# A change to a kernel

A Trainium2 kernel in raw Bass. Each change is traced through the code before it is run; then its result is given, and at the end why.

## The inputs

From the reference program:

~~~python
D_MODEL = 1024
BATCH = 1
SEQ = 512
DEPTH = 1
CHUNK = 64
RET_HEADS = 4
RET_QK_DIM = 256
RET_V_DIM = 256
RET_QK = RET_HEADS * RET_QK_DIM
RET_V = RET_HEADS * RET_V_DIM
POOL_WINDOWS = (2, 4, 8, 16)
POOL_GROUPS = 4
POOL_GROUP_DIM = 256
POOL_WIDTH = POOL_GROUPS * POOL_GROUP_DIM
N_BRANCH = 2
IN_WIDTH = 2 * RET_QK + 2 * RET_V + POOL_WIDTH + N_BRANCH * D_MODEL
D_FF = 2816
ROPE_BASE = 10000.0
NORM_EPS = 1e-6
FFN_RES_WEIGHT = 0.5
D_MIX = D_MODEL
D_CONV = D_MIX // 2
CONV_GROUPS = 8
CONV_GROUP_DIM = D_CONV // CONV_GROUPS
CONV_WIDTH = 3
GDN_HEADS = 4
GDN_HEAD_DIM = (D_MIX - D_CONV) // GDN_HEADS
GDN_WIDTH = GDN_HEADS * GDN_HEAD_DIM
GDN_CONV_WIDTH = 4
GDN_CHUNK = 64
D_IN_PROJ = 3 * D_CONV + 4 * GDN_WIDTH + 2 * GDN_HEADS
_drawn_inputs = setup_inputs
def setup_inputs(seed=0):
    out = dict(first_inputs(seed))
    for name, value in second_inputs(seed + 1).items():
        if name != "x":
            out[name + "_2"] = value
    return out
def setup_inputs(seed=0):
    import zlib
    import numpy as np
    out = dict(_drawn_inputs(seed))
    spreads = {}
    factors = {'norm_ffn1': 3.792,
     'norm_mix': 2.679,
     'gate_bias': 8.0,
     'pool_scale': 4.948,
     'norm_ffn2': 5.662,
     'gdn_dt_bias_2': 64.0,
     'gdn_out_norm_2': 3.844,
     'ffn2_norm_2': 3.477,
     'gdn_A_log_2': 8.0}
    for name, (base, spread) in spreads.items():
        noise = np.random.default_rng([zlib.crc32(name.encode()), seed]).standard_normal(out[name].shape)
        drawn = base * np.exp(spread * noise) if base else spread * noise
        out[name] = __import__('jax').numpy.asarray(drawn.astype(out[name].dtype))
    for name, factor in factors.items():
        out[name] = (out[name] * factor).astype(out[name].dtype)
    return out
~~~

## The kernel

This version passes the check below. Parts that the changes do not touch are left out, as marked.

~~~python
from contextlib import ExitStack
import numpy as np
import concourse.bass as bass
from concourse import mybir
F32 = mybir.dt.float32
F32R = mybir.dt.float32r
ALU = mybir.AluOpType
ACT = mybir.ActivationFunctionType
P = 128
S = 512
D = 1024
KD = D // P
FF = 2816
KF = FF // P
EPS = 1e-6
NT = S // P
HEADS = 4
DK = 256
# ... lines 19 to 21 left out
SLOTS = 4
LIMIT = 211968
LEAD = 2
TILES = 8
# ... lines 26 to 29 left out
FIRST, NB = {}, 0
# ... lines 31 to 33 left out
OUT0, _n = {}, 0
for _name, _count in PHASES:
    OUT0[_name] = _n
# ... lines 37 to 103 left out
RING = {job: int(bank) for job, bank in zip([job for job in PE_ORDER if job[0] in BANKED and job not in
                                             [("ab", (part,)) for part in range(1, 4)]], BANKS)}
VEC = {}
NV = 0
for _name, _n2 in [("norm_ffn1", 8), ("norm_mix", 8), ("gate_bias", 16), ("pool_scale", 8), ("norm_ffn2", 8),
                   ("norm_final", 8), ("ffn1_norm_2", 8), ("mix_norm_2", 8), ("conv_short_w_2", 12),
                   ("conv_out_norm_2", 4), ("gdn_conv_w_2", 48), ("gdn_out_norm_2", 1), ("ffn2_norm_2", 8),
                   ("final_norm_2", 8), ("A_log", 4), ("dt_bias", 4), ("w_ab", 64)]:
    VEC[_name] = NV
    NV += _n2
C_ONES, C_IDENT, C_EPS, C_ONE, C_EDGE = 0, 128, 256, 257, 258
NC0 = C_EDGE + 4 * PADP
C_COS, C_SIN, C_DECAY = 0, S, 2 * S
NC1 = 6 * S
C_TRI, C_STRICT, C_LEVEL = 0, 128, 256
# ... lines 119 to 124 stand in the diff
        def sbuf_at(name, offset, shape, dt=F32):
            with ExitStack() as c:
                if offset:
                    c.enter_context(nc.sbuf_tensor(name + "_below", [P, offset // 4], F32))
                t = c.enter_context(nc.sbuf_tensor(name, [P] + list(shape), dt))
            size = 4 * int(np.prod(shape))
            top[0] = max(top[0], offset + size)
            return t, offset + (size + 31) // 32 * 32
        def sem(name):
            return ctx.enter_context(nc.semaphore(name))
# ... lines 135 to 138 left out
        w_raw, _ = sbuf_at("w_raw", at, [SLOTS, TILES * P])
        w_lo, at = sbuf_at("w_lo", at, [SLOTS, TILES * P], F32R)
        w_hi, at = sbuf_at("w_hi", at, [SLOTS, TILES * P], F32R)
        square, at = sbuf_at("square", at, [2, S])
        sumsq, at = sbuf_at("sumsq", at, [S])
        ident_r, at = sbuf_at("ident_r", at, [P], F32R)
        root, at = sbuf_at("root", at, [8])
        inv, at = sbuf_at("inv", at, [8])
        rstd, at = sbuf_at("rstd", at, [S])
# ... lines 148 to 152 left out
        hid_hi, a = sbuf_at("hid_hi", arena, [KF, S], F32R)
        hid_lo, a = sbuf_at("hid_lo", a, [KF, S], F32R)
# ... lines 155 to 162 left out
        pooled_hi, half = sbuf_at("pooled_hi", arena, [KD, S], F32R)
        pooled_lo, b = sbuf_at("pooled_lo", half, [KD, S], F32R)
        merged1, half = sbuf_at("merged1", arena, [KD, S])
# ... lines 166 to 209 left out
        acc = [ctx.enter_context(nc.psum_tensor(f"acc{i}", [P, S], F32)) for i in range(4)]
        sums = ctx.enter_context(nc.psum_tensor("sums", [P, S], F32))
        mixb = [ctx.enter_context(nc.psum_tensor(f"mixb{i}", [P, S], F32)) for i in range(3)]
        ones, ident = cst[:, C_ONES:C_ONES + P], cst[:, C_IDENT:C_IDENT + P]
        eps, one = cst[:, C_EPS:C_EPS + 1], cst[:, C_ONE:C_ONE + 1]
        def vcol(name, j, n=1):
            return vec[:, VEC[name] + j:VEC[name] + j + n]
# ... lines 217 to 236 left out
        loaded = [sem(f"loaded{i}") for i in range(SLOTS)]
        hi_split = sem("hi_split")
        lo_split = sem("lo_split")
        block_done = sem("block_done")
        drained = sem("drained")
        sq_done = sem("sq_done")
        sq_summed = sem("sq_summed")
# ... lines 244 to 247 left out
        summed = sem("summed")
        rooted = sem("rooted")
# ... lines 250 to 258 left out
        hid_done = sem("hid_done")
# ... lines 260 to 277 left out
        weighted = sem("weighted")
        av_done = sem("av_done")
        ret_copied = sem("ret_copied")
        ret_normed = sem("ret_normed")
        ret_gated = sem("ret_gated")
        merged_sum = sem("merged_sum")
# ... lines 284 to 289 stand in the diff
        ab_copied = sem("ab_copied")
        ab_ready = sem("ab_ready")
        ab_act = sem("ab_act")
        g_cum = sem("g_cum")
        conv_done = sem("conv_done")
        conv_sig = sem("conv_sig")
# ... lines 296 to 351 left out
        def counter(engine, semaphore):
            count = [0]
            def step(instruction):
                count[0] += 1
                instruction.then_inc(semaphore, 1)
                engine.wait_ge(semaphore, count[0])
# ... lines 358 to 368 stand in the diff
                ("ffn2_norm_2", "mix2_out", 1.0), (None, "ffn3_out", 0.5)]
        FFN_NORM = [0, 2, 3, 5]
        block = ctx.enter_context(nc.Block())
        @block.sync
        def _(sp):
            sp.dma_start(vec[:, :], vectors).then_inc(tables_loaded, 16)
            sp.dma_start(w_raw[:, 0, :], weights[0]).then_inc(loaded[0], 16)
            for i in range(4):
                sp.dma_start(h[:, 2 * i:2 * i + 2, :], x_t[:, 2 * i:2 * i + 2, :]).then_inc(x_loaded[i], 16)
            for i in range(1, 4):
                sp.dma_start(w_raw[:, i, :], weights[i]).then_inc(loaded[i], 16)
                if i == 1:
                    sp.dma_start(cst[:, :], const0).then_inc(cst_loaded, 16)
            with sp.Fori(1, NB // SLOTS) as turn:
# ... lines 383 to 392 stand in the diff
                w = slice(j * P, (j + 1) * P)
                pe.matmul(bank, w_hi[:, slot, w], hi, start=start, stop=False)
                pe.matmul(bank, w_hi[:, slot, w], lo, start=False, stop=False)
                return pe.matmul(bank, w_lo[:, slot, w], hi, start=False, stop=stop)
            def take_block(n):
                pe.wait_ge(lo_split, n + 1)
            def take_bank(a):
                if a >= 4:
                    pe.wait_ge(drained, a - 3)
            def dense(n, a, hi, lo, middle=None, tiles=None):
                take_block(n)
                take_bank(a)
                for k in range(KD):
                    if tiles:
                        pe.wait_ge(tiles, k + 1)
                    last = product(n % SLOTS, k, acc[a % 4][:, :], hi[:, k, :], lo[:, k, :], k == 0, k == KD - 1)
                    if k == 3 and middle:
                        middle()
                last.then_inc(block_done, 1)
            def norm_sum(name, sources, wait, value):
                pe.wait_ge(wait, value)
                if SUM[name]:
                    pe.wait_ge(rooted, SUM[name])
                for i, source in enumerate(sources):
                    last = pe.matmul(sums[:, :], ones, source, start=i == 0, stop=i == len(sources) - 1)
                last.then_inc(summed, 1)
            def token_sums(name):
                pe.wait_ge(rooted, SUM[name])
                for t in range(NT):
                    last = pe.matmul(sums[:, t:t + 1], sumsq[:, t * P:(t + 1) * P], ones[:, 0:1], start=True, stop=True)
                last.then_inc(summed, 1)
            def ffn(f):
                first, out0 = FIRST[f"ffn{f}_in"], OUT0[f"ffn{f}_in"]
                r = FFN_NORM[f]
                for k in range(KD):
                    pe.wait_ge(x_done, KD * r + k + 1)
                    if k == 0:
                        take_block(first)
                        take_bank(out0)
                    last = product(0, k, acc[0][:, :], x_hi[:, k, :], x_lo[:, k, :], k == 0, k == KD - 1)
                last.then_inc(block_done, 1)
                if f:
                    norm_sum(f"norm{r}", [sumsq[:, :]], sq_summed, KD * (r + 1))
                dense(first + 1, out0 + 1, x_hi, x_lo)
                if f == 0:
                    pe.wait_ge(cst_loaded, 16)
                    pe.wait_ge(odd_summed, KD // 2)
                    norm_sum("norm0", [sumsq[:, :], sumsq2[:, :]], sq_summed, KD)
                if f == 2:
                    norm_sum("norm3b", [sumsq2[:, :]], sq2_summed, KD)
                dense(first + 2, out0 + 2, x_hi, x_lo)
                dense(first + 3, out0 + 3, x_hi, x_lo)
                with pe.Fori(1, 2 * KF // SLOTS) as i:
                    for b in range(SLOTS):
                        pe.wait_ge(lo_split, SLOTS * i + (first + b + 1))
                        pe.wait_ge(drained, SLOTS * i + (out0 + b - 3))
                        for k in range(KD):
# ... lines 450 to 467 stand in the diff
                    if kind == "gate":
                        if phase == "ret_up" and m == 0:
                            tail = f"ret{HEADS - 1}"
                            dense(first, out0, x_hi, x_lo, middle=lambda: norm_sum(
                                tail, [square[:, 0, :], square[:, 1, :]], ret_copied, 2 * HEADS))
                        else:
                            dense(first + j, out0 + j, x_hi, x_lo)
                    else:
                        if m == 0 and phase == "pool_up":
                            pe.wait_ge(drained, OUT0["pool_mix"] + 8)
                        dense(first + j, out0 + j, hi, lo, tiles=mix_done if m == 0 and phase == "ret_up" else None)
            emptied = {}
            ring = [acc[2], acc[3]] + mixb
            def take(job, semaphore, value):
# ... lines 482 to 484 left out
                elif at < 2:
                    pe.wait_ge(drained, OUT0["gdn"])
                emptied[at] = (semaphore, value)
                return ring[at]
            def piece(i):
                j, k = i // KD, i % KD
                n, a = FIRST["gdn"], OUT0["gdn"]
# ... lines 492 to 506 left out
                if k == KD - 1:
                    last.then_inc(block_done, 1)
# ... lines 509 to 514 left out
            def ab(part):
# ... lines 516 to 519 left out
                pe.wait_ge(x_done, KD * 4 + 2 * part + 2)
# ... lines 521 to 530 left out
            def cum(i):
# ... lines 532 to 535 left out
                pe.matmul(bank[:, 16:32], ones, sm("g"), start=True, stop=True).then_inc(ab_done, 1)
            def k_sum(hd):
                if hd == 0:
                    pe.wait_ge(rooted, SUM["tok4"] + 1)
                pe.wait_ge(l2_sq, hd + 1)
                for t in range(NT):
                    col = HEADS * t + hd
# ... lines 543 to 545 left out
            def q_sum(hd):
# ... lines 547 to 549 left out
                for t in range(NT):
                    col = 16 + HEADS * t + hd
# ... lines 552 to 676 left out
            def conv_spread(i):
                bank = take(("cspread", (i,)), c_normed, i + 1)
                pe.wait_ge(inverted, i + 1)
                for t in range(NT):
                    for g in range(2):
                        half = slice(64 * g, 64 * g + 64)
# ... lines 683 to 705 left out
            def values(half):
                n, a = FIRST[("v", "v2")[half]], OUT0[("v", "v2")[half]]
                for part in range(4):
# ... lines 709 to 721 left out
                    last.then_inc(block_done, 1)
# ... lines 723 to 727 left out
            for g in range(4):
# ... lines 729 to 735 left out
                last.then_inc(block_done, 1)
            gated_mix("pool_up", mix_hi, mix_lo)
            n, a = FIRST["heads"], OUT0["heads"]
            for hd in range(HEADS):
# ... lines 740 to 762 left out
                for e in range(2):
# ... lines 764 to 767 left out
                    col = hd * DK + e * P
# ... lines 769 to 775 left out
            for m, ks in [(0, range(KD - 1)), (1, range(KD - 1)), (0, range(KD - 1, KD)),
# ... lines 777 to 780 left out
                for k in ks:
                    if m == 0:
                        pe.wait_ge(merged_done, k + 1)
                    last = product((n + m) % SLOTS, k, acc[(a + m) % 4][:, :], merged_hi[:, k, :], merged_lo[:, k, :],
                                   k == 0, k == KD - 1)
                if ks[-1] == KD - 1:
                    last.then_inc(block_done, 1)
# ... lines 788 to 791 left out
            n, a = FIRST["mix2_out"], OUT0["mix2_out"]
            for m in range(KD):
# ... lines 794 to 799 left out
                else:
                    take_bank(a + m)
                for i in range(HEADS):
                    if m == 0:
                        pe.wait_ge(o_split, NT)
                    last = product((n + m // 2) % SLOTS, 4 * (m % 2) + i, acc[(a + m) % 4][:, :], gdn_hi[:, i, :],
# ... lines 806 to 812 stand in the diff
                if n < NB:
                    slot = n % SLOTS
                    act.wait_ge(loaded[slot], 16 * (n // SLOTS + 1))
                    act.activation(w_hi[:, slot, :], w_raw[:, slot, :], ACT.Copy).then_inc(hi_split, 1)
            def split_in_loop(b, turn):
                slot = b % SLOTS
                act.wait_ge(loaded[slot], 16 * turn + 16 * (b // SLOTS + 1))
                act.activation(w_hi[:, slot, :], w_raw[:, slot, :], ACT.Copy).then_inc(hi_split, 1)
            def residual(r, m):
                gain, phase, _ = NORM[r]
                act.wait_ge(drained, OUT0[phase] + m + 1)
                i = KD * r + m
                if i >= 2:
                    act.wait_ge(sq_summed, i - 1)
                act.activation(square[:, m % 2, :], h[:, m, :], ACT.Square).then_inc(sq_done, 1)
                if r == 3:
                    act.wait_ge(chained, m + 1)
                    if m >= 2:
                        act.wait_ge(sq2_summed, m - 1)
# ... lines 832 to 837 stand in the diff
            def ffn(f):
                first, out0 = FIRST[f"ffn{f}_in"], OUT0[f"ffn{f}_in"]
                def half_pair(b, i, turn, u):
                    if isinstance(i, int):
                        split(first + SLOTS * i + b + LEAD)
                    else:
                        split_in_loop(b + LEAD, turn)
                def turn_of(i):
                    q0 = 2 * i
                    turn = i + first // SLOTS
                    for u in range(2):
                        half_pair(2 * u, i, turn, u)
                        act.wait_ge(drained, 2 * q0 + (out0 + 2 * u + 1))
                        act.activation(f_sig[:, u, :], f_gate[:, u, :], ACT.Sigmoid).then_inc(f_sig_done, 1)
                        half_pair(2 * u + 1, i, turn, u)
                        act.wait_ge(drained, 2 * q0 + (out0 + 2 * u + 2))
                        act.activation(hid_hi[:, q0 + u, :], f_hid[:, u, :], ACT.Copy).then_inc(hid_hi_done, 1)
                r = FFN_NORM[f]
                split(first + LEAD)
                take_root(f"norm{r}", 1.0 / D, r_one[:, :] if f == 2 else rstd[:, :])
                split(first + 1 + LEAD)
                if f == 2:
                    act.wait_ge(h_chain, 1)
                    act.activation(rstd[:, :], rstd[:, :], ACT.Sqrt, scale=1.0 / D, bias=eps).then_inc(rooted, 1)
                split(first + 2 + LEAD)
                for u in range(2):
                    act.wait_ge(drained, out0 + 2 * u + 1)
                    act.activation(f_sig[:, u, :], f_gate[:, u, :], ACT.Sigmoid).then_inc(f_sig_done, 1)
                    if u:
                        split(first + 2 * u + 1 + LEAD)
                    act.wait_ge(drained, out0 + 2 * u + 2)
                    act.activation(hid_hi[:, u, :], f_hid[:, u, :], ACT.Copy).then_inc(hid_hi_done, 1)
                with act.Fori(1, 2 * KF // SLOTS) as i:
                    turn_of(i)
                first, r = FIRST[f"ffn{f}_out"], [1, 3, 4, 6][f]
# ... lines 873 to 879 stand in the diff
                for j, (kind, m) in enumerate(GATED):
                    split(first + j + LEAD)
                    if kind == "gate":
                        if phase == "ret_up" and m == 0:
                            ret_tail_root(HEADS - 1)
                        act.wait_ge(drained, out0 + j + 1)
                        act.activation(m_sig[:, m % 2, :], m_tmp[:, m % 2, :], ACT.Sigmoid,
                                       bias=vcol("gate_bias", KD * branch + m)).then_inc(m_sig_done, 1)
                        if phase == "ret_up" and m == 0:
                            ret_tail_split(HEADS - 1)
                    elif phase == "ret_up":
                        act.wait_ge(merged_sum, m + 1)
                        act.activation(merged_hi[:, m, :], merged1[:, m, :], ACT.Copy).then_inc(merged_hi_done, 1)
            def ret_tail_root(hd):
                take_root(f"ret{hd}", 1.0 / DK, sumsq[:, :])
            def ret_tail_split(hd):
                for e in range(2):
                    act.wait_ge(ret_gated, 2 * hd + e + 1)
                    act.activation(mix_hi[:, 2 * hd + e, :], r_raw[:, e, :], ACT.Copy).then_inc(mix_hi_done, 1)
            split(0)
            act.wait_ge(tables_loaded, 16)
            for m in range(KD):
                act.wait_ge(x_loaded[m // 2], 16)
                act.activation(x_hi[:, m, :], h[:, m, :], ACT.Copy, scale=vcol("norm_ffn1", m)).then_inc(x_hi_done, 1)
            split(1)
            for m in range(0, KD, 2):
                if m >= 4:
                    act.wait_ge(sq_summed, m - 2)
                act.activation(square[:, m // 2 % 2, :], h[:, m, :], ACT.Square).then_inc(sq_done, 2)
                if m >= 4:
                    act.wait_ge(odd_summed, m // 2 - 1)
                act.activation(square2[:, m // 2 % 2, :], h[:, m + 1, :], ACT.Square).then_inc(odd_done, 1)
            act.wait_ge(cst_loaded, 16)
            act.activation(ident_r[:, :], ident, ACT.Copy).then_inc(ident_done, 1)
            ffn(0)
            n, a = FIRST["pool_in"], OUT0["pool_in"]
            def pooled_split(j):
                act.wait_ge(pool_out_done, j + 1)
                act.activation(pooled_hi[:, j, :], p_out[:, j % 2, :], ACT.Copy).then_inc(pooled_hi_done, 1)
# ... lines 919 to 927 left out
            for g in range(4):
                split(n + g + LEAD)
                act.wait_ge(block_done, n + g + 1)
                for m in range(2):
                    j = 2 * g + m
                    act.activation(mix_hi[:, j, :], acc[(a + j) % 4][:, :], ACT.Copy,
                                   scale=vcol("pool_scale", j)).then_inc(mix_hi_done, 1)
            gated_mix("pool_up", 0)
            n, a = FIRST["heads"], OUT0["heads"]
            for hd in range(HEADS):
# ... lines 938 to 950 left out
                for e in range(2):
# ... lines 952 to 956 left out
                    act.activation(square[:, e, :], bank[:, :], ACT.Square).then_inc(ret_copied, 1)
# ... lines 958 to 975 left out
            def ab_copy(i):
                act.wait_ge(ab_done, 1)
                act.activation(c_gate[0:8, 0, :], ring[RING["ab", (0,)]][0:8, :], ACT.Copy).then_inc(ab_copied, 1)
# ... lines 979 to 995 left out
            def sigmoid(s):
# ... lines 997 to 1003 left out
                else:
                    act.wait_ge(conv_done, CONV.index(name) + 1)
                    source = c_acc[:, CONV.index(name) % 2, :]
                act.activation(c_sig[:, s % 2, :], source, ACT.Sigmoid).then_inc(conv_sig, 1)
            def square_k(hd):
# ... lines 1009 to 1011 left out
                act.activation(square[:, hd % 2, :], k_t[:, hd, :], ACT.Square).then_inc(l2_sq, 1)
            def square_q(hd):
                act.wait_ge(l2_summed, HEADS + hd - 1)
                act.wait_ge(silu_done, SILU_OF[f"q{hd}"] + 1)
                act.activation(square[:, hd % 2, :], q_t[:, hd, :], ACT.Square).then_inc(l2_sq, 1)
            def key_root(i):
                act.wait_ge(l2_summed, HEADS)
                act.activation(sm("nk"), sums[:, 0:16], ACT.Sqrt, bias=eps).then_inc(k_rooted, 1)
            def key_copy(hd):
                act.wait_ge(k_turned, hd + 1)
                act.activation(k_tk[:, :, hd, :], bank_of("turnk", hd)[:, 0:NT - 1, :], ACT.Copy).then_inc(k_copied, 1)
# ... lines 1023 to 1025 left out
            def lower_copy(c):
                act.wait_ge(l_turned, c + 1)
                act.activation(chunk(lower_t, c), bank_of("turnl", c), ACT.Copy).then_inc(lt_copied, 1)
            def x_copy(c, k):
                act.wait_ge(x_turned[c], k + 1)
                act.activation(chunk(lower_x, c), bank_of("turnx", c, k), ACT.Copy).then_inc(x_copied[c], 1)
            def new_copy(c):
                act.wait_ge(vn_done, c + 1)
                act.activation(v_tk[:, c, :, :], bank_of("vn", c), ACT.Copy).then_inc(vn_copied, 1)
            def query_scale(c):
# ... lines 1036 to 1038 left out
                for hd in range(HEADS):
                    last = act.activation(chunk(lower_x, c)[:, hd, :], bank[:, hd, :], ACT.Copy,
                                          scale=sm("e_cum")[:, 4 * c + hd:4 * c + hd + 1])
# ... lines 1042 to 1048 left out
            def out_root(c):
                act.wait_ge(om_done, c + 1)
                m = sm("msq")[:, 4 * c:4 * c + 4]
                act.activation(m, m, ACT.Sqrt).then_inc(o_rooted, 1)
            def out_hi(c):
                act.wait_ge(o_gated, c + 1)
                act.activation(chunk(gdn_hi, c), chunk(z_t, c), ACT.Copy).then_inc(o_hi, 1)
            def conv_square(i):
                act.wait_ge(l2_summed, min(2 * HEADS, 2 * HEADS - 1 + i))
                if i >= 2:
                    act.wait_ge(summed, SUM[f"conv{i - 2}"] + 1)
                act.wait_ge(drained, a + BLOCKS.index(f"b{i}") + 1)
                act.activation(square[:, i % 2, :], c_y[:, i % 2, :], ACT.Square).then_inc(c_sq, 1)
            def conv_root(i):
                act.wait_ge(c_mean, i + 1)
                act.activation(root[:, 0:8], root[:, 0:8], ACT.Sqrt).then_inc(rooted, 1)
            def first_tap(ci):
                name = CONV[ci]
                act.wait_ge(drained, a + BLOCKS.index(name) + 1)
                if ci >= 2:
                    act.wait_ge(silu_done, SILU_OF[CONV[ci - 2]] + 1)
                act.activation(c_acc[:, ci % 2, :], c_raw[:, ci % 2, 1:1 + S], ACT.Copy,
                               scale=vcol("gdn_conv_w_2", HEADS * "qkv".index(name[0]) + int(name[1]))).then_inc(tap_done, 1)
            def conv_first_tap(i):
                act.wait_ge(drained, a + BLOCKS.index(f"h{i}") + 1)
                act.wait_ge(silu_done, max(ALL_OF[kind] for kind in "kqv"))
                if i >= 2:
                    act.wait_ge(drained, a + BLOCKS.index(f"b{i - 2}") + 1)
                act.activation(c_acc[:, i % 2, :], c_raw[:, i % 2, 2:2 + S], ACT.Copy,
                               scale=vcol("conv_short_w_2", i)).then_inc(c_tap_done, 1)
            def conv_hi(i):
# ... lines 1080 to 1083 left out
                act.activation(final_hi[:, i, :], c_y[:, i % 2, :], ACT.Copy).then_inc(c_hi, 1)
# ... lines 1085 to 1092 left out
            n, a = FIRST["mix2_out"], OUT0["mix2_out"]
            for m in range(KD):
                i = KD * 5 + m
                act.wait_ge(drained, a + m + 1)
                act.activation(x_hi[:, m, :], h[:, m, :], ACT.Copy, scale=vcol("ffn2_norm_2", m)).then_inc(x_hi_done, 1)
                act.wait_ge(sq_summed, i - 1)
                act.activation(square[:, m % 2, :], h[:, m, :], ACT.Square).then_inc(sq_done, 1)
# ... lines 1100 to 1106 stand in the diff
            def split(n):
                if n < NB:
                    slot = n % SLOTS
                    dve.wait_ge(hi_split, n + 1)
                    dve.tensor_tensor(w_lo[:, slot, :], w_raw[:, slot, :], w_hi[:, slot, :].bitcast(F32),
                                      ALU.subtract).then_inc(lo_split, 1)
            def residual(r, m):
                gain, phase, scale = NORM[r]
                if phase:
                    a = OUT0[phase] + m
                    first = FIRST[phase]
                    dve.wait_ge(block_done, first + (3 * m + 3 if phase.startswith("ffn") else m + 1))
                    if r == 4 and m == 0:
                        dve.wait_ge(h_final, KD)
                    dve.scalar_tensor_tensor(h[:, m, :], acc[a % 4][:, :], scale, h[:, m, :], ALU.mult,
                                             ALU.add).then_inc(drained, 1)
                if r == 3:
                    dve.wait_ge(sq_done, KD * r + m + 1)
                    dve.tensor_scalar(h[:, m, :], h[:, m, :], vcol("norm_final", m), None,
                                      ALU.mult).then_inc(chained, 1)
                if gain:
# ... lines 1128 to 1133 stand in the diff
                dve.wait_ge(normed, WIDE[name] + 1)
            def token_inverse(name):
                dve.wait_ge(rooted, SUM[name] + 1)
                step(dve.reciprocal(rtok[:, 0:4], root[:, 0:4]))
            def ffn(f):
                first, out0 = FIRST[f"ffn{f}_in"], OUT0[f"ffn{f}_in"]
# ... lines 1140 to 1142 left out
                invert_root(f"norm{r}", r_one[:, :] if f == 2 else rstd[:, :])
                if f == 2:
                    dve.wait_ge(summed, SUM["norm3b"] + 1)
                    step(dve.tensor_tensor(rstd[:, :], sums[:, :], r_one[:, :], ALU.mult))
                    dve.tensor_tensor(rstd[:, :], rstd[:, :], r_one[:, :], ALU.mult).then_inc(h_chain, 1)
                    invert_root("norm3b", rstd[:, :])
                    step(dve.tensor_tensor(rstd[:, :], rstd[:, :], r_one[:, :], ALU.mult))
                for u in range(2):
                    dve.wait_ge(block_done, first + 2 * u + 1)
                    dve.tensor_tensor(f_gate[:, u, :], acc[2 * u][:, :], rstd[:, :], ALU.mult).then_inc(drained, 1)
                    split(first + u + 2 + LEAD)
                    dve.wait_ge(block_done, first + 2 * u + 2)
                    dve.wait_ge(f_mul_done, KF * f + u + 1)
                    dve.tensor_tensor(f_hid[:, u, :], acc[2 * u + 1][:, :], f_mul[:, u, :],
                                      ALU.mult).then_inc(drained, 1)
                with dve.Fori(1, 2 * KF // SLOTS) as i:
                    for u in range(2):
                        for b in (2 * u, 2 * u + 1):
                            slot = (b + LEAD) % SLOTS
                            dve.wait_ge(hi_split, SLOTS * i + (first + b + LEAD + 1))
                            dve.tensor_tensor(w_lo[:, slot, :], w_raw[:, slot, :], w_hi[:, slot, :].bitcast(F32),
                                              ALU.subtract).then_inc(lo_split, 1)
                            dve.wait_ge(block_done, SLOTS * i + (first + b + 1))
                            if b % 2 == 0:
                                dve.tensor_tensor(f_gate[:, u, :], acc[b][:, :], rstd[:, :],
                                                  ALU.mult).then_inc(drained, 1)
                            else:
                                dve.wait_ge(f_mul_done, 2 * i + (KF * f + u + 1))
                                dve.tensor_tensor(f_hid[:, u, :], acc[b][:, :], f_mul[:, u, :],
                                                  ALU.mult).then_inc(drained, 1)
                first, r = FIRST[f"ffn{f}_out"], [1, 3, 4, 6][f]
# ... lines 1174 to 1180 stand in the diff
                    split(first + j + LEAD)
                    if phase == "ret_up" and j == 0:
                        ret_tail_inverse(HEADS - 1)
                    dve.wait_ge(block_done, first + j + 1)
                    bank = acc[(out0 + j) % 4][:, :]
                    if kind == "gate":
# ... lines 1187 to 1190 left out
                        dve.tensor_tensor(m_tmp[:, m % 2, :], bank, rstd[:, :], ALU.mult).then_inc(drained, 1)
# ... lines 1192 to 1198 left out
                    else:
                        dve.tensor_tensor(m_tmp[:, m % 2, :], bank, m_sig[:, m % 2, :], ALU.mult).then_inc(drained, 1)
                        dve.wait_ge(drained, out0 + j + 1)
                        dve.tensor_tensor(merged1[:, m, :], merged1[:, m, :], m_tmp[:, m % 2, :],
                                          ALU.add).then_inc(merged_sum, 1)
# ... lines 1204 to 1208 left out
            def ret_tail_norm(hd):
                for e in range(2):
                    dve.tensor_tensor(r_raw[:, e, :], r_raw[:, e, :], sumsq[:, :], ALU.mult).then_inc(ret_normed, 1)
# ... lines 1212 to 1222 left out
            for i in range(KD // 2):
# ... lines 1224 to 1226 left out
                else:
                    dve.wait_ge(odd_summed, i)
                    dve.tensor_tensor(sumsq2[:, :], sumsq2[:, :], square2[:, i % 2, :], ALU.add).then_inc(odd_summed, 1)
# ... lines 1230 to 1235 left out
            for b in range(16):
                half, j = b // 8, 4 * (b // 8) + b % 4
# ... lines 1238 to 1245 left out
                if b % 8 < 4:
                    dve.wait_ge(block_done, n + b + 1)
# ... lines 1248 to 1251 left out
                elif b % 4 == 3:
                    dve.wait_ge(block_done, n + b + 1)
# ... lines 1254 to 1376 left out
            def evacuate(j):
# ... lines 1378 to 1380 left out
                bank, scale = acc[j % 2][:, :], rstd[:, :]
# ... lines 1382 to 1388 left out
                elif kind == "c":
                    dve.wait_ge(ab_done, 2)
                    out, scale = c_gate[:, u, :], rstd2[:, :]
                elif kind == "h":
# ... lines 1393 to 1396 left out
                    out, scale = c_raw[:, u, 4:], c_gate[:, u, :]
                else:
# ... lines 1399 to 1403 left out
                    out, scale = c_y[:, u, :], c_acc[:, u, :]
# ... lines 1405 to 1456 left out
                dve.tensor_tensor(chunk(level_mp, c), bank_of("first", c, i), over_heads(C_LEVEL + (i + 1) * P),
                                  ALU.mult).then_inc(p_copied[c], 1)
# ... lines 1459 to 1463 left out
            def value_scale(hd):
# ... lines 1465 to 1467 left out
                scale = ch("beta_n")[:, :, hd].unsqueeze(2).to_broadcast([P, NT, W2])
# ... lines 1469 to 1488 left out
            def out_add(c):
# ... lines 1490 to 1493 left out
                else:
                    dve.wait_ge(oq_done, c)
                    dve.wait_ge(r_done, c)
                    dve.tensor_tensor(chunk(level_mp, c), bank_of("av", c), chunk(lower_x, c), ALU.add).then_inc(o_done, 1)
            def out_mean(c):
# ... lines 1499 to 1501 left out
                dve.scalar_tensor_tensor(m, m, 1.0 / W2, sm("e_q")[:, 4 * c:4 * c + 4], ALU.mult,
                                         ALU.add).then_inc(om_done, 1)
# ... lines 1504 to 1528 left out
            def conv_mean(i):
                dve.wait_ge(summed, SUM[f"conv{i}"] + 1)
                if i:
                    dve.wait_ge(inverted, i)
                dve.scalar_tensor_tensor(root[:, 0:8].rearrange("p (t g) -> p t g", t=NT),
                                         sums[:, 0:8].rearrange("p (t g) -> p t g", t=NT), 1.0 / 64,
                                         sm("e_conv")[:, 0:4].unsqueeze(2).to_broadcast([P, NT, 2]), ALU.mult,
                                         ALU.add).then_inc(c_mean, 1)
            def conv_inverse(i):
                dve.wait_ge(rooted, SUM[f"conv{i}"] + 1)
                if i:
                    dve.wait_ge(spread, i)
                dve.reciprocal(inv[:, 0:8], root[:, 0:8]).then_inc(inverted, 1)
# ... lines 1542 to 1560 left out
            n, a = FIRST["mix2_out"], OUT0["mix2_out"]
            def mixed_lo(m):
                dve.wait_ge(x_hi_done, KD * 5 + m + 1)
                dve.scalar_tensor_tensor(x_lo[:, m, :], h[:, m, :], vcol("ffn2_norm_2", m), x_hi[:, m, :].bitcast(F32),
                                         ALU.mult, ALU.subtract).then_inc(x_done, 1)
            for m in range(KD):
                if m % 2 == 0:
                    dve.wait_ge(half_done, 4 + m // 2 + 1)
                else:
                    dve.wait_ge(block_done, n + m // 2 + 1)
                dve.tensor_tensor(h[:, m, :], acc[(a + m) % 4][:, :], h[:, m, :], ALU.add).then_inc(drained, 1)
                if m:
                    mixed_lo(m - 1)
                if m % 2 and m < KD - 1:
                    split(n + m // 2 + LEAD)
# ... lines 1576 to 1585 stand in the diff
            def add_square(r, m):
                i = KD * r + m
# ... lines 1588 to 1594 stand in the diff
                    pool.tensor_tensor(sumsq[:, :], sumsq[:, :], square[:, m % 2, :], ALU.add).then_inc(sq_summed, 1)
                if r == 3:
                    pool.wait_ge(sq2_done, m + 1)
                    if m == 0:
                        pool.tensor_copy(sumsq2[:, :], square2[:, 0, :]).then_inc(sq2_summed, 1)
                    else:
                        pool.wait_ge(sq2_summed, m)
                        pool.tensor_tensor(sumsq2[:, :], sumsq2[:, :], square2[:, m % 2, :],
                                           ALU.add).then_inc(sq2_summed, 1)
            def ffn(f):
                out0 = OUT0[f"ffn{f}_in"]
                with pool.Fori(0, KF // 2) as i:
                    for u in range(2):
                        q = 2 * i + (KF * f + u)
                        pool.wait_ge(f_sig_done, q + 1)
                        pool.tensor_tensor(f_mul[:, u, :], f_gate[:, u, :], f_sig[:, u, :], ALU.mult).then_inc(f_step, 1)
                        pool.wait_ge(f_step, q + 1)
                        pool.tensor_tensor(f_mul[:, u, :], f_mul[:, u, :], rstd[:, :], ALU.mult).then_inc(f_mul_done, 1)
                        pool.wait_ge(hid_hi_done, q + 1)
                        pool.tensor_tensor(hid_lo[:, 2 * i + u, :], f_hid[:, u, :], hid_hi[:, 2 * i + u, :].bitcast(F32),
                                           ALU.subtract).then_inc(hid_done, 1)
                if f == 2:
# ... lines 1617 to 1624 stand in the diff
                    pool.tensor_copy(sumsq[:, :], square[:, 0, :]).then_inc(sq_summed, 2)
                else:
                    pool.wait_ge(sq_summed, 2 * i)
                    pool.tensor_tensor(sumsq[:, :], sumsq[:, :], square[:, i % 2, :], ALU.add).then_inc(sq_summed, 2)
            ffn(0)
            pool.memset(p_raw[:, :, 0:PADP], 0.0)
            pool.memset(p_sum[:, :, 0:PADP], 0.0).then_inc(zeroed, 1)
            pool.wait_ge(summed, SUM["norm1"] + 1)
            pool.dma_start(k1c[:, :], const1).then_inc(k1_loaded, 16)
            pool.wait_ge(zeroed, 1)
            for j in range(8):
                g, u = j // 2, j % 2
                pool.wait_ge(drained, OUT0[("pool_in", "pool_in2")[j // 4]] + j % 4 + 1)
                src, width, to = p_raw[:, u, :], 1, 0
                while width < POOL[g]:
                    step(pool.tensor_tensor(p_sum[:, to, PADP:], src[:, PADP:], src[:, PADP - width:PADP + S - width],
                                            ALU.add))
# ... lines 1642 to 1654 left out
            for hd in range(HEADS):
                o = a + 6 * hd
                for pair in range(2):
# ... lines 1658 to 1660 left out
                    pool.tensor_tensor(qk[:, 2 * pair + 1, :], rot[:, 2, :], rot[:, 3, :], ALU.add).then_inc(rotated, 1)
# ... lines 1662 to 1672 left out
            pool.wait_ge(summed, SUM["norm4"] + 1)
# ... lines 1674 to 1732 left out
    for half in range(2):
# ... lines 1734 to 1749 left out
def _constants():
# ... lines 1751 to 1755 left out
    half = P
# ... lines 1757 to 1787 left out
~~~

## The check

Each version is built for the chip and then run in the instruction-level simulator with its race detector on. The run must end, and the outputs must be finite and agree with the reference within bounds. A version can fail by a data race, a semaphore race, a deadlock, NaN or inf, wrong values, a read of memory that it has not written, or a refusal by the build. The simulator fills memory that was never written with NaN and refuses most reads of bytes that still belong to an earlier tile.

## Change 1, to the kernel above

~~~diff
--- before.py
+++ after.py
@@ -119,6 +119,9 @@
 LEVELS = 7
 C_GROUP = C_LEVEL + LEVELS * P
 NC2 = C_GROUP + 2
+DVE_LAST = [0, 1, 2, 3, 4, 7]
+POOL_LAST = [5, 6]
+LAST_ORDER = [0, 1, 2, 5, 3, 4, 6, 7]
 def build(nc, weights, x_t, vectors, const0, const1, const2, out):
     with ExitStack() as ctx:
         top = [0]
@@ -284,6 +287,16 @@
         merged_hi_done = sem("merged_hi_done")
         merged_done = sem("merged_done")
         y_ready = sem("y_ready")
+        y_ready2 = sem("y_ready2")
+        y_scaled = sem("y_scaled")
+        tail_done = sem("tail_done")
+        tail_h = sem("tail_h")
+        tail_sq = sem("tail_sq")
+        tail_summed = sem("tail_summed")
+        tail_root = sem("tail_root")
+        tail_inv = sem("tail_inv")
+        tail_spread = sem("tail_spread")
+        tail_copied = sem("tail_copied")
         stored = sem("stored")
         ab_done = sem("ab_done")
         wab_done = sem("wab_done")
@@ -358,11 +371,11 @@
             return step
         SUM = {}
         for name in (["norm0", "norm1", "tok1"] + [f"ret{i}" for i in range(HEADS)] + ["norm2", "norm3", "norm3b",
-                     "norm4", "tok4"] + [f"conv{i}" for i in range(4)] + ["norm5", "norm6"]):
+                     "norm4", "tok4"] + [f"conv{i}" for i in range(4)] + ["norm5"]):
             SUM[name] = len(SUM)
         WIDE = {}
         for name in (["norm0", "norm1"] + [f"ret{i}" for i in range(HEADS)] + ["norm2", "norm3", "norm3b", "norm4",
-                     "norm5", "norm6"]):
+                     "norm5"]):
             WIDE[name] = len(WIDE)
         NORM = [("norm_ffn1", None, None), ("norm_mix", "ffn0_out", 0.5), ("norm_ffn2", "mix_out", 1.0),
                 ("ffn1_norm_2", "ffn1_out", 0.5), ("mix_norm_2", "ffn2_out", 0.5),
@@ -383,10 +396,15 @@
                 for slot in range(SLOTS):
                     sp.wait_ge(block_done, SLOTS * turn + (slot - SLOTS + 1))
                     sp.dma_start(w_raw[:, slot, :], weights[SLOTS * turn + slot]).then_inc(loaded[slot], 16)
-            for m in range(KD):
-                sp.wait_ge(y_ready, m + 1)
-                sp.dma_start(out[:, m, :], h[:, m, :]).then_inc(stored, 16)
-            sp.wait_ge(stored, 16 * KD)
+            for t in range(2):
+                half = slice(t * S // 2, (t + 1) * S // 2)
+                for i, m in enumerate(LAST_ORDER):
+                    if m in POOL_LAST:
+                        sp.wait_ge(y_ready2, len(POOL_LAST) * t + POOL_LAST.index(m) + 1)
+                    else:
+                        sp.wait_ge(y_ready, len(DVE_LAST) * t + DVE_LAST.index(m) + 1)
+                    sp.dma_start(out[:, m, half], h[:, m, half]).then_inc(stored, 16)
+            sp.wait_ge(stored, 2 * 16 * KD)
         @block.tensor
         def _(pe):
             def product(slot, j, bank, hi, lo, start, stop):
@@ -450,18 +468,60 @@
                             last = product(b, k, acc[b][:, :], x_hi[:, k, :], x_lo[:, k, :], k == 0, k == KD - 1)
                         last.then_inc(block_done, 1)
                 first, out0 = FIRST[f"ffn{f}_out"], OUT0[f"ffn{f}_out"]
-                with pe.Fori(0, KD // 4) as i:
-                    for m in range(4):
-                        pe.wait_ge(drained, 4 * i + (out0 + m - 3))
-                        for part in range(3):
-                            b = 3 * m + part
-                            pe.wait_ge(lo_split, 12 * i + (first + b + 1))
-                            upto = min(KF, TILES * (part + 1))
-                            pe.wait_ge(hid_done, KF * f + upto)
-                            for k in range(TILES * part, upto):
-                                last = product(b % SLOTS, k - TILES * part, acc[m][:, :], hid_hi[:, k, :],
-                                               hid_lo[:, k, :], k == 0, k == KF - 1)
-                            last.then_inc(block_done, 1)
+                def out_tile(i, m):
+                    pe.wait_ge(drained, 4 * i + (out0 + m - 3))
+                    for part in range(3):
+                        b = 3 * m + part
+                        pe.wait_ge(lo_split, 12 * i + (first + b + 1))
+                        upto = min(KF, TILES * (part + 1))
+                        pe.wait_ge(hid_done, KF * f + upto)
+                        for k in range(TILES * part, upto):
+                            last = product(b % SLOTS, k - TILES * part, acc[m][:, :], hid_hi[:, k, :],
+                                           hid_lo[:, k, :], k == 0, k == KF - 1)
+                        last.then_inc(block_done, 1)
+                if f < 3:
+                    with pe.Fori(0, KD // 4) as i:
+                        for m in range(4):
+                            out_tile(i, m)
+                else:
+                    for m in range(KD - 1):
+                        out_tile(m // 4, m % 4)
+                    last_tile(first + 3 * (KD - 1), out0 + KD - 1)
+            def last_sum(t):
+                if t == 0:
+                    pe.wait_ge(rooted, SUM["norm5"] + 1)
+                    pe.wait_ge(sq_summed, 7 * KD - 1)
+                pe.wait_ge(tail_sq, t + 1)
+                for i in (2 * t, 2 * t + 1):
+                    tokens = slice(i * P, (i + 1) * P)
+                    pe.matmul(sums[:, i:i + 1], sumsq[:, tokens], ones[:, 0:1], start=True, stop=False)
+                    last = pe.matmul(sums[:, i:i + 1], square[:, 1, tokens], ones[:, 0:1], start=False, stop=True)
+                last.then_inc(tail_summed, 1)
+            def last_spread(t):
+                pe.wait_ge(tail_inv, t + 1)
+                for i in range(2):
+                    col = 2 * t + i
+                    last = pe.matmul(mixb[t][:, i * P:(i + 1) * P], inv[:, col:col + 1].to_broadcast([P, P]), ident,
+                                     start=True, stop=True)
+                last.then_inc(tail_spread, 1)
+            def last_tile(n, a):
+                take_bank(a)
+                for t in range(2):
+                    half = slice(t * S // 2, (t + 1) * S // 2)
+                    for k in range(KF):
+                        part = k // TILES
+                        if t == 0 and k % TILES == 0:
+                            pe.wait_ge(lo_split, n + part + 1)
+                            pe.wait_ge(hid_done, KF * 4)
+                        last = product((n + part) % SLOTS, k % TILES, acc[a % 4][:, half], hid_hi[:, k, half],
+                                       hid_lo[:, k, half], k == 0, k == KF - 1)
+                        if t == 1 and k == 9:
+                            last_sum(0)
+                        if t == 1 and k == 18:
+                            last_spread(0)
+                    last.then_inc(tail_done, 1)
+                last_sum(1)
+                last_spread(1)
             def gated_mix(phase, hi, lo):
                 first, out0 = FIRST[phase], OUT0[phase]
                 for j, (kind, m) in enumerate(GATED):
@@ -806,7 +866,6 @@
                                    gdn_lo[:, i, :], i == 0, i == HEADS - 1)
                 last.then_inc(block_done if m % 2 else half_done, 1)
             ffn(3)
-            norm_sum("norm6", [sumsq[:, :]], sq_summed, 7 * KD)
         @block.scalar
         def _(act):
             def split(n):
@@ -832,6 +891,21 @@
                     act.activation(square2[:, m % 2, :], h[:, m, :], ACT.Square).then_inc(sq2_done, 1)
                 if gain:
                     act.activation(x_hi[:, m, :], h[:, m, :], ACT.Copy, scale=vcol(gain, m)).then_inc(x_hi_done, 1)
+                if r == 6:
+                    act.activation(h[:, m, :], h[:, m, :], ACT.Copy, scale=vcol("final_norm_2", m)).then_inc(y_scaled, 1)
+            def last_tile():
+                m = KD - 1
+                act.wait_ge(sq_summed, 7 * KD - 2)
+                for t in range(2):
+                    half = slice(t * S // 2, (t + 1) * S // 2)
+                    act.wait_ge(tail_h, t + 1)
+                    act.activation(square[:, 1, half], h[:, m, half], ACT.Square).then_inc(tail_sq, 1)
+                    act.activation(h[:, m, half], h[:, m, half], ACT.Copy, scale=vcol("final_norm_2", m)).then_inc(y_scaled, 1)
+                    act.wait_ge(tail_summed, t + 1)
+                    act.activation(root[:, 2 * t:2 * t + 2], sums[:, 2 * t:2 * t + 2], ACT.Sqrt, scale=1.0 / D,
+                                   bias=eps).then_inc(tail_root, 1)
+                    act.wait_ge(tail_spread, t + 1)
+                    act.activation(rstd[:, half], mixb[t][:, 0:S // 2], ACT.Copy).then_inc(tail_copied, 1)
             def take_root(name, scale, out):
                 act.wait_ge(summed, SUM[name] + 1)
                 act.activation(out, sums[:, 0:out.shape[-1]], ACT.Sqrt, scale=scale, bias=eps).then_inc(rooted, 1)
@@ -873,7 +947,10 @@
                 for m in range(KD):
                     for part in range(3):
                         split(first + 3 * m + part + LEAD)
-                    residual(r, m)
+                    if r == 6 and m == KD - 1:
+                        last_tile()
+                    else:
+                        residual(r, m)
             def gated_mix(phase, sig0):
                 first, out0 = FIRST[phase], OUT0[phase]
                 branch = 0 if phase == "ret_up" else 1
@@ -1100,7 +1177,6 @@
                 if m % 2:
                     split(n + m // 2 + LEAD)
             ffn(3)
-            take_root("norm6", 1.0 / D, rstd[:, :])
         @block.vector
         def _(dve):
             step = counter(dve, dve_step)
@@ -1128,6 +1204,29 @@
                     dve.wait_ge(x_hi_done, KD * [0, 1, 2, 3, 4, 5][r] + m + 1)
                     dve.scalar_tensor_tensor(x_lo[:, m, :], h[:, m, :], vcol(gain, m), x_hi[:, m, :].bitcast(F32),
                                              ALU.mult, ALU.subtract).then_inc(x_done, 1)
+            def last_tile():
+                m, a = KD - 1, OUT0["ffn3_out"] + KD - 1
+                def evacuate_half(t):
+                    half = slice(t * S // 2, (t + 1) * S // 2)
+                    dve.wait_ge(tail_done, t + 1)
+                    dve.scalar_tensor_tensor(h[:, m, half], acc[a % 4][:, half], 0.5, h[:, m, half], ALU.mult,
+                                             ALU.add).then_inc(tail_h, 1)
+                def inverse(t):
+                    dve.wait_ge(tail_root, t + 1)
+                    dve.reciprocal(inv[:, 2 * t:2 * t + 2], root[:, 2 * t:2 * t + 2]).then_inc(tail_inv, 1)
+                def scaled(t, tiles):
+                    half = slice(t * S // 2, (t + 1) * S // 2)
+                    dve.wait_ge(tail_spread, t + 1)
+                    for i in tiles:
+                        dve.wait_ge(y_scaled, i + 1 if i < m else KD + t)
+                        dve.tensor_tensor(h[:, i, half], mixb[t][:, 0:S // 2], h[:, i, half], ALU.mult).then_inc(y_ready, 1)
+                evacuate_half(0)
+                inverse(0)
+                scaled(0, DVE_LAST[:4])
+                evacuate_half(1)
+                scaled(0, DVE_LAST[4:])
+                inverse(1)
+                scaled(1, DVE_LAST)
             def invert_root(name, r):
                 dve.wait_ge(rooted, SUM[name] + 1)
                 dve.reciprocal(r, r).then_inc(normed, 1)
@@ -1174,7 +1273,10 @@
                 for m in range(KD):
                     for part in range(3):
                         split(first + 3 * m + part + LEAD)
-                    residual(r, m)
+                    if r == 6 and m == KD - 1:
+                        last_tile()
+                    else:
+                        residual(r, m)
             def gated_mix(phase, sig0):
                 first, out0 = FIRST[phase], OUT0[phase]
                 for j, (kind, m) in enumerate(GATED):
@@ -1576,10 +1678,6 @@
             mixed_lo(KD - 1)
             split(n + 3 + LEAD)
             ffn(3)
-            invert_root("norm6", rstd[:, :])
-            for m in range(KD):
-                dve.scalar_tensor_tensor(h[:, m, :], h[:, m, :], vcol("final_norm_2", m), rstd[:, :], ALU.mult,
-                                         ALU.mult).then_inc(y_ready, 1)
         @block.gpsimd
         def _(pool):
             step = counter(pool, pool_step)
@@ -1588,7 +1686,7 @@
                 pool.wait_ge(sq_done, i + 1)
                 if m == 0:
                     if r:
-                        pool.wait_ge(summed, SUM[f"norm{r}"])
+                        pool.wait_ge(summed, SUM[f"norm{r}"] if r < 6 else len(SUM))
                     pool.tensor_copy(sumsq[:, :], square[:, 0, :]).then_inc(sq_summed, 1)
                 else:
                     pool.wait_ge(sq_summed, i)
@@ -1617,8 +1715,15 @@
                     for m in range(KD):
                         pool.tensor_tensor(h[:, m, :], h[:, m, :], r_one[:, :], ALU.mult).then_inc(h_final, 1)
                 r = [1, 3, 4, 6][f]
-                for m in range(KD):
+                for m in range(KD if f < 3 else KD - 1):
                     add_square(r, m)
+                if f == 3:
+                    for t in range(2):
+                        half = slice(t * S // 2, (t + 1) * S // 2)
+                        pool.wait_ge(tail_copied, t + 1)
+                        for m in POOL_LAST:
+                            pool.wait_ge(y_scaled, m + 1)
+                            pool.tensor_tensor(h[:, m, half], h[:, m, half], rstd[:, half], ALU.mult).then_inc(y_ready2, 1)
             for i in range(KD // 2):
                 pool.wait_ge(sq_done, 2 * i + 2)
                 if i == 0:
~~~

### Trace

1. Hunks in order.
 - Constants `DVE_LAST`, `POOL_LAST` and `LAST_ORDER` split the eight output tiles between two engines.
 - Ten semaphores are added (`y_ready2`, `y_scaled`, `tail_*`).
 - "norm6" leaves `SUM` and `WIDE`.
 - Sync stores 16 half tiles instead of 8 tiles.
 - PE: `out_tile` replaces the loop body. For f = 3, m = 0..6 are unrolled and m = 7 becomes `last_tile`, with `last_sum` (bank `sums`) and `last_spread` (banks `mixb[0]`, `mixb[1]`). The norm6 sum is removed.
 - ACT: `residual(6, m)` scales `h` in place. `last_tile` squares, scales, roots into `root`, and copies into `rstd`. The norm6 root is removed.
 - DVE: `last_tile` evacuates halves of `acc[a % 4]`, inverts into `inv`, and multiplies `h`. The old final loop is removed.
 - Pool: the wait for r = 6 changes, `add_square` stops at m = 6, and tiles 5 and 6 are multiplied by `rstd`.

2. Removal of norm6. It was the last name, so its index equals the new `len(SUM)`. `pool.wait_ge(summed, SUM[f"norm{r}"] if r < 6 else len(SUM))` therefore waits for the same value as before, the one norm5's sum produces. `rooted` in `last_sum` is awaited at `SUM["norm5"] + 1`, which is also the old value. Both agree.

3. Does losing three `block_done` increments starve the loads? The last tile's blocks are NB-3..NB-1, so `block_done` ends at NB-3. Sync's largest wait is at turn NB/4-1, slot 3: `SLOTS * turn + (slot - SLOTS + 1)` = NB-4. It is met. DVE's `residual(6, 6)` waits for first+21 = NB-3, also met. The last tile no longer increments `drained`, and the replacement code waits on `tail_h` instead.

4. PE blocks. For m = 0, 3, 6, `out_tile(m // 4, m % 4)` waits for `drained` at out0-3, out0 and out0+3, with block indices b = 0, 9 and 6, the last with 12·1 added. These match the former loop. In `last_tile`, a = out0+7, and `take_bank` waits for out0+4, the evacuation of tile 3 from the same bank. Parts 0, 1, 2 use slots (n+part)%4 and wait for `lo_split` at n+1..n+3 = NB. ACT and DVE run `split(first + 21 + 0 + LEAD)` = block NB-1 before their `last_tile`. Nothing later overwrites those three slots, so the t = 1 pass still has its weights.

5. Accumulation bits in `acc[3]`. Half 0 runs k = 0..21 with start at 0; half 1 then starts in the same bank. The Trainium skill's page "PSUM — Partial Sum Buffer" says the first matmul clears the written bits of the whole bank in its quadrants, but not the data. Half 0 is already complete, so its data stays. `last_sum` has short groups in one bank: column 0 finishes before column 1 starts. No partial sum is lost.

6. Is anything ordering DVE's read of half 0 against PE's writes of half 1? PE ends half 0 with `last.then_inc(tail_done, 1)` and goes straight on to `acc[a % 4][:, half]` for t = 1. The next PE wait is in `last_sum(0)`, after k = 9. DVE does `dve.wait_ge(tail_done, t + 1)` and reads `acc[a % 4][:, half]` for t = 0. `acc[i]` is [128, 512] fp32, 2048 bytes, exactly one bank. Products k = 0..9 of half 1, thirty matmuls, therefore write columns 256..511 of bank 3 while DVE may read columns 0..255 of the same bank and quadrants. The bytes are disjoint, but the bank is not. The same skill page states that a TensorE write and a VectorE read of one bank and quadrant collide even at disjoint columns, and asks for a guard by bank. Only `tail_sq` at k = 9 brings PE behind this read. This remains open as a bank conflict.

7. Other bank sharing. After `last_spread(t)`, ACT copies `mixb[t][:, 0:S // 2]` on `tail_spread`, while DVE multiplies from the same slice on the same semaphore. Neither waits for the other, so two engines read one bank unordered. This is also a collision by that page. PE's spread(1) writes `mixb[1]`, so it does not meet the readers of `mixb[0]`. For `sums`: PE reaches `last_sum(1)` after `last_spread(0)`, which waits for `tail_inv` 1, hence `tail_root` 1, hence ACT's read of columns 0:2. That bank is ordered.

8. Square and sum. ACT writes `square[:, 1, half]` after `sq_summed` ≥ 54. Tile 5 of r = 6 has i = 53 and brings the count to 54, so its use of slot 1 is over. PE waits for 7·8-1 = 55, which tile 6 supplies (48+7). It then adds tile 7's squares from `square[:, 1, tokens]` after `tail_sq`. All eight tiles are counted.

9. Root and broadcast. `root[:, 0:2]` is written by ACT, inverted by DVE into `inv[:, 0:2]`, and read by PE after `tail_inv` 1. At t = 1 columns 2:4 are used, disjoint from the first pair. `inv[:, col:col + 1].to_broadcast([P, P])` as the stationary operand against `ident` gives inv[token n] in column n of every partition, as required for token-major columns of `h`. Scale 1/D and eps match the old root.

10. `h` in place. For m < 7, DVE evacuates, ACT waits for `drained`, squares, then scales and increments `y_scaled` to m+1. The square only reads `h`. For tile 7 the counts are 8 and 9, matched by `KD + t`. Pool waits for 6 and 7 for tiles 5 and 6, plus `tail_copied`. DVE owns 0..4 and 7, so no tile has two multipliers. `rstd` is rewritten after `tail_spread`; Pool's and DVE's ffn readers finished before `hid_done` reached KF·4.

11. Stores. DVE issues 0, 1, 2, 3, then 4, 7: `y_ready` 1..6, then 7..12. `6 * t + index + 1` matches. Pool gives 1, 2, then 3, 4. `stored` ends at 16·16 = 256, the value awaited.

12. Cycles. DVE evacuate(0) needs only `tail_done` 1; ACT then squares; PE's sum(0) and ACT's root follow, then DVE's inverse, PE's spread(0), and DVE's first four tiles. PE finishes half 1 without needing those tiles. DVE evacuate(1) releases ACT's second turn, then sum(1), inverse(1), spread(1). No wait points backwards, so there is no deadlock. Each new semaphore has one incrementing engine and monotone waits. The number of semaphores already held is partly in lines left out.

13. Weighing. Arithmetic, counts and liveness close. Two places do not close: PE writing half 1 of `acc[3]` against DVE reading half 0 (step 6), and ACT and DVE reading `mixb[t]` together (step 7). The first is met first, and nothing orders it on any schedule. Using `mixb[t]`, a bank per half, separates spread(1) from the readers of the first half; the accumulator has no such separation. What remains uncertain is whether the detector judges by bank or only by bytes. The forecast is a PSUM bank conflict between the second-half matmuls and `evacuate_half(0)`.

Verdict before the run: it fails with a data race (chance of passing: 38 in 100).

### Result

The version failed with a data race.

~~~text
PsumBankConflict: PSUM bank conflict (core 0): DVE READ(acc3) and the earlier PE WRITE(acc3) both use PSUM bank 3, partitions 0-31, and nothing orders them: the earlier instruction is PE instruction #9849 and engine DVE is only synchronized with PE instructions through #9830.
Prior Instruction I-6877 :  PE Matmult out=[dt.float32@acc3_set+256:[[512, 128], [1, 256]]] in=[dt.float32r@hid_hi_set+3328:[[11264, 128], [1, 256]], dt.float32r@w_hi_set+1792:[[4096, 128], [1, 128]]] start_tensor_calc=False stop_tensor_calc=False tile_size=(128, 128) tile_position=(0, 0) 
Current Instruction I-10272 : DVE TensorScalarPtr wait:S[tail_done]>=1 out=[dt.float32@h_set+3584:[[4096, 128], [1, 256]]] in=[dt.float32@acc3_set:[[512, 128], [1, 256]], 0.5, dt.float32@h_set+3584:[[4096, 128], [1, 256]]] op0=AluOpType.mult reverse0=False op1=AluOpType.add reverse1=False apply_transpose=False is_tensor_scalar_addr=False is_scalar_tensor_tensor=True is_tensor_tensor_scan=False negate_second_output=False  update:S[tail_h]++1
~~~

## Trying a fix

Step 6 found this: PE #9849 writes columns 256..511 of `acc3` while DVE, synchronized only through #9830 by `tail_done` >= 1, reads columns 0..255 of bank 3. Each half needs its own bank. Step 7's shared `mixb[t]` reads need an order too.

~~~diff
--- before.py
+++ after.py
@@ -506,6 +506,6 @@
                 last.then_inc(tail_spread, 1)
             def last_tile(n, a):
-                take_bank(a)
                 for t in range(2):
+                    take_bank(a + t)
                     half = slice(t * S // 2, (t + 1) * S // 2)
                     for k in range(KF):
@@ -514,5 +514,5 @@
                             pe.wait_ge(lo_split, n + part + 1)
                             pe.wait_ge(hid_done, KF * 4)
-                        last = product((n + part) % SLOTS, k % TILES, acc[a % 4][:, half], hid_hi[:, k, half],
+                        last = product((n + part) % SLOTS, k % TILES, acc[(a + t) % 4][:, half], hid_hi[:, k, half],
                                        hid_lo[:, k, half], k == 0, k == KF - 1)
                         if t == 1 and k == 9:
@@ -1210,5 +1210,5 @@
                     half = slice(t * S // 2, (t + 1) * S // 2)
                     dve.wait_ge(tail_done, t + 1)
-                    dve.scalar_tensor_tensor(h[:, m, half], acc[a % 4][:, half], 0.5, h[:, m, half], ALU.mult,
+                    dve.scalar_tensor_tensor(h[:, m, half], acc[(a + t) % 4][:, half], 0.5, h[:, m, half], ALU.mult,
                                              ALU.add).then_inc(tail_h, 1)
                 def inverse(t):
@@ -1217,5 +1217,5 @@
                 def scaled(t, tiles):
                     half = slice(t * S // 2, (t + 1) * S // 2)
-                    dve.wait_ge(tail_spread, t + 1)
+                    dve.wait_ge(tail_copied, t + 1)
                     for i in tiles:
                         dve.wait_ge(y_scaled, i + 1 if i < m else KD + t)
~~~

Half 1 moves to `acc[0]`, last used by tile 4; `take_bank(a + 1)` waits for `drained` at `OUT0["ffn3_out"]` + 5, which tile 4's evacuation supplies. Bank 3 then has no writer during the first read. `tail_copied` puts DVE's reads of `mixb[t]` behind ACT's copy, and ACT needs nothing from those multiplies, so no cycle arises. The main risk is a tail fault that the first message hid, possibly resting on left-out lines; passing is more likely. Chance of passing: 85 in 100.

The patched version passed the check.

The run confirms that the four hunks together pass (not run on a chip); neither the second bank nor the `tail_copied` wait was tested alone. The patch cures the conflict. "Each half needs its own bank" is too strong: a PE wait for `tail_h` before half 1 would also do, losing that overlap. "ACT needs nothing from those multiplies" holds per `t` only: ACT's second `tail_h` follows four multiplies of `scaled(0)`. DVE's multiplies no longer overlap ACT's copy.

## Why change 1 failed

The PSUM page of the Trainium skill decides this, as does the message: two engines need ordering per bank and 32-partition quadrant, and disjoint columns do not help. Before the change, `block_done` released DVE after the whole tile, and PE reused the bank only after `drained`. A chip would be harmed too: the page reports an error status and wrong data from colliding readers (this kernel on a chip: not run).

The trace in hindsight. The forecast was right. Step 6 decided it, and its thirty unordered matmuls (k = 0..9, three each) contain the reported one, the nineteenth. One clause is false: step 12's "monotone waits". On `y_scaled`, DVE's waits in `scaled` rise to 8 for t = 0 and start again at 1 for t = 1, and Pool's go 6, 7, 6, 7. This is harmless, because the semaphore only rises and the repeated waits are already met. The result settles step 13's doubt "whether the detector judges by bank or only by bytes": the columns differ and the bank was reported. Step 7's second conflict was reported by no run. The patched version orders those two reads through `tail_copied`, so its pass does not show whether the check would have refused them. Step 12 left the semaphore total open; the pass shows that it fits.

To carry over. When a matmul tile is split into column halves so that one can be evacuated early, check whether both halves lie in one PSUM bank. The semaphore for the finished half does not order the read against the other half's matmuls.
